# Hybrid attention/HGRN/MoE step: expert weight-slot order and prefetch, first token tile's expert outputs summed on VectorE, TensorE prologue reordered with filler products

A Trainium2 kernel in raw Bass, reviewed for correctness before it was run.

## The reference

~~~python
import jax, jax.numpy as jnp
from jax import lax
import numpy as np
D_MODEL = 1024
BATCH = 1
SEQ = 128
DEPTH = 2
DEC_BATCH = 1
DEC_SEQ = 256
PAST_LEN = 128
GRID_W = 64
N_Q_HEADS = 8
N_KV_HEADS = 2
GQA_GROUP = N_Q_HEADS // N_KV_HEADS
HEAD_DIM = 64
AXIS_DIM = HEAD_DIM // 2
ATTN_WIDTH = N_Q_HEADS * HEAD_DIM
KV_WIDTH = N_KV_HEADS * HEAD_DIM
ROPE_THETA = 10000.0
Q_BLOCK = 128
HGRN_HEADS = 4
HGRN_K = 128
HGRN_V = 128
HGRN_WIDTH = HGRN_HEADS * HGRN_K
HGRN_CHUNK = 64
N_EXPERTS = 16
N_GROUPS = 4
EXPERTS_PER_GROUP = N_EXPERTS // N_GROUPS
TOP_K = 2
D_FF = 512
EPS = 1e-6
IN_WIDTHS = (ATTN_WIDTH, KV_WIDTH, KV_WIDTH, HGRN_WIDTH, HGRN_WIDTH, HGRN_WIDTH, HGRN_WIDTH, HGRN_WIDTH, D_MODEL, D_MODEL)
IN_COLS = ATTN_WIDTH + 2 * KV_WIDTH + 5 * HGRN_WIDTH + 2 * D_MODEL
kernel_name = 'hybrid_gqa_hgrn2_moe_diffusion_step'
F32 = jnp.float32
def split_points():
    pts, acc = [], 0
    for w in IN_WIDTHS[:-1]:
        acc += w
        pts.append(acc)
    return pts
def rms_norm(x, w):
    xf = x.astype(F32)
    y = xf * lax.rsqrt(jnp.mean(xf * xf, axis=-1, keepdims=True) + EPS)
    return (y * w.astype(F32)).astype(x.dtype)
def modulation(silu_cond, w_mod_l, b_mod_l):
    m = silu_cond @ w_mod_l + b_mod_l
    return jnp.split(m[:, None, :], 6, axis=-1)
def modulate(x, w, shift, scale):
    return rms_norm(x, w) * (1 + scale) + shift
def axial_rope_tables(n_tokens):
    rows = n_tokens // GRID_W
    row_ids = jnp.repeat(jnp.arange(rows), GRID_W).astype(F32)
    col_ids = jnp.tile(jnp.arange(GRID_W), rows).astype(F32)
    inv_freq = ROPE_THETA ** (-jnp.arange(0, AXIS_DIM, 2, dtype=F32) / AXIS_DIM)
    ang_r = row_ids[:, None] * inv_freq[None, :]
    ang_c = col_ids[:, None] * inv_freq[None, :]
    ang = jnp.concatenate([ang_r, ang_r, ang_c, ang_c], axis=-1)
    return jnp.cos(ang), jnp.sin(ang)
def apply_axial_rope(x, cos, sin):
    quarter = AXIS_DIM // 2
    def rot_half(u):
        return jnp.concatenate([-u[..., quarter:], u[..., :quarter]], axis=-1)
    rotated = jnp.concatenate([rot_half(x[..., :AXIS_DIM]), rot_half(x[..., AXIS_DIM:])], axis=-1)
    return (x.astype(F32) * cos + rotated.astype(F32) * sin).astype(x.dtype)
def block_attention(q, k, v):
    b, hkv, g, t, hd = q.shape
    nb = t // Q_BLOCK
    qb = q.reshape(b, hkv, g, nb, Q_BLOCK, hd).transpose(3, 0, 1, 2, 4, 5)
    kf, vf = k.astype(F32), v.astype(F32)
    scale = hd ** -0.5
    def one_block(qblk):
        s = jnp.einsum('bhgqd,bhkd->bhgqk', qblk.astype(F32), kf) * scale
        p = jax.nn.softmax(s, axis=-1)
        return jnp.einsum('bhgqk,bhkd->bhgqd', p, vf).astype(q.dtype)
    out = lax.map(one_block, qb)
    return out.transpose(1, 2, 3, 0, 4, 5).reshape(b, hkv * g, t, hd)
def hgrn_chunk_scan(q, k, v, log_f, s0):
    b, h, t, _ = q.shape
    dv = v.shape[-1]
    nc = t // HGRN_CHUNK
    def to_chunks(a):
        return a.reshape(b, h, nc, HGRN_CHUNK, a.shape[-1]).transpose(2, 0, 1, 3, 4).astype(F32)
    incl = jnp.tril(jnp.ones((HGRN_CHUNK, HGRN_CHUNK), dtype=bool))[:, :, None]
    def step(state, blk):
        qc, kc, vc, gc = blk
        bcum = jnp.cumsum(gc, axis=2)
        o_inter = jnp.einsum('bhck,bhkv->bhcv', qc * jnp.exp(bcum), state)
        diff = bcum[:, :, :, None, :] - bcum[:, :, None, :, :]
        decay = jnp.exp(jnp.where(incl, diff, -jnp.inf))
        scores = jnp.einsum('bhtk,bhsk,bhtsk->bhts', qc, kc, decay)
        o_intra = jnp.einsum('bhts,bhsv->bhtv', scores, vc)
        b_last = bcum[:, :, -1:, :]
        k_dec = kc * jnp.exp(b_last - bcum)
        new_state = jnp.exp(b_last[:, :, 0, :])[..., None] * state + jnp.einsum('bhsk,bhsv->bhkv', k_dec, vc)
        return new_state, o_inter + o_intra
    s_final, o = lax.scan(step, s0.astype(F32), (to_chunks(q), to_chunks(k), to_chunks(v), to_chunks(log_f)))
    return o.transpose(1, 2, 0, 3, 4).reshape(b, h, t, dv), s_final
def layer_lower_bounds(lb_logits):
    p = jax.nn.softmax(lb_logits.astype(F32), axis=0)
    return jnp.cumsum(p, axis=0) - p[0:1]
def hgrn_branch(h_q, h_ff, h_fb, h_i, h_g, lb_f, lb_b, hnorm_w, s0_f, s0_b):
    b, t, _ = h_q.shape
    def heads(a, d):
        return a.reshape(b, t, HGRN_HEADS, d).transpose(0, 2, 1, 3)
    q = heads(jax.nn.silu(h_q.astype(F32)), HGRN_K) * (HGRN_K ** -0.5)
    v = heads(h_i.astype(F32), HGRN_V)
    def gates(hf, lb):
        f = lb + (1.0 - lb) * jax.nn.sigmoid(hf.astype(F32))
        return heads(1.0 - f, HGRN_K), heads(jnp.log(f), HGRN_K)
    k_f, lf_f = gates(h_ff, lb_f)
    k_b, lf_b = gates(h_fb, lb_b)
    o_f, s_f = hgrn_chunk_scan(q, k_f, v, lf_f, s0_f)
    def flip(a):
        return jnp.flip(a, axis=2)
    o_b, s_b = hgrn_chunk_scan(flip(q), flip(k_b), flip(v), flip(lf_b), s0_b)
    o = o_f + flip(o_b)
    o = rms_norm(o, hnorm_w) * jax.nn.silu(heads(h_g.astype(F32), HGRN_V))
    o = o.transpose(0, 2, 1, 3).reshape(b, t, HGRN_WIDTH).astype(h_q.dtype)
    return o, s_f, s_b
def token_mixer(h, lw, rope, ctx):
    b, t, _ = h.shape
    a_q, a_k, a_v, h_q, h_ff, h_fb, h_i, h_g, g_attn, g_hgrn = jnp.split(h @ lw['w_in'], split_points(), axis=-1)
    q = rms_norm(a_q.reshape(b, t, N_Q_HEADS, HEAD_DIM), lw['q_norm']).transpose(0, 2, 1, 3)
    k = rms_norm(a_k.reshape(b, t, N_KV_HEADS, HEAD_DIM), lw['k_norm']).transpose(0, 2, 1, 3)
    v = a_v.reshape(b, t, N_KV_HEADS, HEAD_DIM).transpose(0, 2, 1, 3)
    if ctx is None:
        keys, vals = k, v
        s0_f = jnp.zeros((b, HGRN_HEADS, HGRN_K, HGRN_V), F32)
        s0_b = jnp.zeros((b, HGRN_HEADS, HGRN_K, HGRN_V), F32)
    else:
        ctx_k, ctx_v, s0_f, s0_b = ctx
        cos, sin = rope
        q = apply_axial_rope(q, cos, sin)
        k = apply_axial_rope(k, cos, sin)
        keys = jnp.concatenate([k, ctx_k.astype(k.dtype)], axis=2)
        vals = jnp.concatenate([v, ctx_v.astype(v.dtype)], axis=2)
    attn = block_attention(q.reshape(b, N_KV_HEADS, GQA_GROUP, t, HEAD_DIM), keys, vals)
    attn = attn.transpose(0, 2, 1, 3).reshape(b, t, ATTN_WIDTH)
    rec, s_f, s_b = hgrn_branch(h_q, h_ff, h_fb, h_i, h_g, lw['lb_f'], lw['lb_b'], lw['hnorm'], s0_f, s0_b)
    merged = (jax.nn.sigmoid(g_attn) * (attn @ lw['w_br_attn'])
              + jax.nn.sigmoid(g_hgrn) * (rec @ lw['w_br_hgrn']))
    return merged @ lw['w_out'], (k, v, s_f, s_b)
def moe_ffn(h, lw):
    b, t, d = h.shape
    xt = h.reshape(b * t, d)
    scores = jax.nn.sigmoid((xt @ lw['w_router']).astype(F32))
    sel = scores + lw['b_router'].astype(F32)
    grp_score = lax.top_k(sel.reshape(-1, N_GROUPS, EXPERTS_PER_GROUP), TOP_K)[0].sum(-1)
    best = jnp.argmax(grp_score, axis=-1)
    in_group = (jnp.arange(N_EXPERTS) // EXPERTS_PER_GROUP)[None, :] == best[:, None]
    _, idx = lax.top_k(jnp.where(in_group, sel, -jnp.inf), TOP_K)
    w = jnp.take_along_axis(scores, idx, axis=-1)
    w = w / jnp.sum(w, axis=-1, keepdims=True)
    gates = jnp.sum(jax.nn.one_hot(idx, N_EXPERTS, dtype=F32) * w[..., None], axis=1)
    act = jax.nn.silu(jnp.einsum('nd,edf->nef', xt, lw['w_gate'])) * jnp.einsum('nd,edf->nef', xt, lw['w_up'])
    y = jnp.einsum('nef,efd->nd', act * gates[..., None].astype(act.dtype), lw['w_down'])
    return y.reshape(b, t, d)
def run_layer(x, silu_cond, lw, rope, ctx):
    sh1, sc1, g1, sh2, sc2, g2 = modulation(silu_cond, lw['w_mod'], lw['b_mod'])
    out, ctx_tensors = token_mixer(modulate(x, lw['norm1'], sh1, sc1), lw, rope, ctx)
    x = x + g1 * out
    x = x + g2 * moe_ffn(modulate(x, lw['norm2'], sh2, sc2), lw)
    return x, ctx_tensors
def setup_inputs(seed: int = 0) -> dict:
    key = jax.random.key(seed)
    ks = jax.random.split(key, 32)
    def nrm(k, shape, scale=1.0):
        return jax.random.normal(k, shape, F32) * scale
    return {
        'x_prompt': nrm(ks[0], (BATCH, SEQ, D_MODEL)),
        'x_sample': nrm(ks[1], (DEC_BATCH, DEC_SEQ, D_MODEL)),
        'cache_k': nrm(ks[2], (DEC_BATCH, DEPTH, N_KV_HEADS, PAST_LEN, HEAD_DIM)),
        'cache_v': nrm(ks[3], (DEC_BATCH, DEPTH, N_KV_HEADS, PAST_LEN, HEAD_DIM)),
        'state_fwd': nrm(ks[4], (DEC_BATCH, DEPTH, HGRN_HEADS, HGRN_K, HGRN_V), 0.5),
        'state_bwd': nrm(ks[5], (DEC_BATCH, DEPTH, HGRN_HEADS, HGRN_K, HGRN_V), 0.5),
        'c': nrm(ks[6], (DEC_BATCH, D_MODEL)),
        'c_ctx': nrm(ks[7], (D_MODEL,)),
        'norm1_w': 1.0 + nrm(ks[8], (DEPTH, D_MODEL), 0.02),
        'norm2_w': 1.0 + nrm(ks[9], (DEPTH, D_MODEL), 0.02),
        'w_mod': nrm(ks[10], (DEPTH, D_MODEL, 6 * D_MODEL), 0.5 * D_MODEL ** -0.5),
        'b_mod': nrm(ks[11], (DEPTH, 6 * D_MODEL), 0.02),
        'w_in': nrm(ks[12], (DEPTH, D_MODEL, IN_COLS), D_MODEL ** -0.5),
        'q_norm_w': 1.0 + nrm(ks[13], (DEPTH, HEAD_DIM), 0.02),
        'k_norm_w': 1.0 + nrm(ks[14], (DEPTH, HEAD_DIM), 0.02),
        'hgrn_lb_fwd': 1.0 + nrm(ks[15], (DEPTH, HGRN_WIDTH), 0.1),
        'hgrn_lb_bwd': 1.0 + nrm(ks[16], (DEPTH, HGRN_WIDTH), 0.1),
        'hgrn_norm_w': 1.0 + nrm(ks[17], (DEPTH, HGRN_V), 0.02),
        'w_br_attn': nrm(ks[18], (DEPTH, ATTN_WIDTH, D_MODEL), ATTN_WIDTH ** -0.5),
        'w_br_hgrn': nrm(ks[19], (DEPTH, HGRN_WIDTH, D_MODEL), HGRN_WIDTH ** -0.5),
        'w_out': nrm(ks[20], (DEPTH, D_MODEL, D_MODEL), D_MODEL ** -0.5),
        'w_router': nrm(ks[21], (D_MODEL, N_EXPERTS), D_MODEL ** -0.5),
        'b_router': nrm(ks[22], (N_EXPERTS,), 0.01),
        'w_exp_gate': nrm(ks[23], (DEPTH, N_EXPERTS, D_MODEL, D_FF), D_MODEL ** -0.5),
        'w_exp_up': nrm(ks[24], (DEPTH, N_EXPERTS, D_MODEL, D_FF), D_MODEL ** -0.5),
        'w_exp_down': nrm(ks[25], (DEPTH, N_EXPERTS, D_FF, D_MODEL), D_FF ** -0.5),
    }
def reference(x_prompt, x_sample, cache_k, cache_v, state_fwd, state_bwd, c, c_ctx,
              norm1_w, norm2_w, w_mod, b_mod, w_in, q_norm_w, k_norm_w, hgrn_lb_fwd, hgrn_lb_bwd,
              hgrn_norm_w, w_br_attn, w_br_hgrn, w_out, w_router, b_router,
              w_exp_gate, w_exp_up, w_exp_down):
    lb_f_all = layer_lower_bounds(hgrn_lb_fwd)
    lb_b_all = layer_lower_bounds(hgrn_lb_bwd)
    def layer_weights(l):
        return {'norm1': norm1_w[l], 'norm2': norm2_w[l], 'w_mod': w_mod[l], 'b_mod': b_mod[l],
                'w_in': w_in[l], 'q_norm': q_norm_w[l], 'k_norm': k_norm_w[l],
                'lb_f': lb_f_all[l], 'lb_b': lb_b_all[l], 'hnorm': hgrn_norm_w[l],
                'w_br_attn': w_br_attn[l], 'w_br_hgrn': w_br_hgrn[l], 'w_out': w_out[l],
                'w_router': w_router, 'b_router': b_router,
                'w_gate': w_exp_gate[l], 'w_up': w_exp_up[l], 'w_down': w_exp_down[l]}
    silu_ctx = jax.nn.silu(c_ctx)[None, :]
    xp = x_prompt
    ks_out, vs_out, sf_out, sb_out = [], [], [], []
    for l in range(DEPTH):
        xp, (kc, vc, sf, sb) = run_layer(xp, silu_ctx, layer_weights(l), None, None)
        ks_out.append(kc)
        vs_out.append(vc)
        sf_out.append(sf)
        sb_out.append(sb)
    new_cache_k = jnp.stack(ks_out, axis=1)
    new_cache_v = jnp.stack(vs_out, axis=1)
    new_state_fwd = jnp.stack(sf_out, axis=1)
    new_state_bwd = jnp.stack(sb_out, axis=1)
    rope = axial_rope_tables(x_sample.shape[1])
    silu_c = jax.nn.silu(c)
    xs = x_sample
    for l in range(DEPTH):
        ctx = (cache_k[:, l], cache_v[:, l], state_fwd[:, l], state_bwd[:, l])
        xs, _ = run_layer(xs, silu_c, layer_weights(l), rope, ctx)
    return (xp, xs, new_cache_k, new_cache_v, new_state_fwd, new_state_bwd)
_drawn_inputs = setup_inputs
def setup_inputs(seed=0):
    import zlib
    import numpy as np
    out = dict(_drawn_inputs(seed))
    spreads = {}
    factors = {'cache_k': 3.142,
     'state_fwd': 8.0,
     'state_bwd': 8.0,
     'norm1_w': 2.798,
     'q_norm_w': 8.0,
     'k_norm_w': 2.86,
     'hgrn_norm_w': 4.239}
    for name, (base, spread) in spreads.items():
        noise = np.random.default_rng([zlib.crc32(name.encode()), seed]).standard_normal(out[name].shape)
        drawn = base * np.exp(spread * noise) if base else spread * noise
        out[name] = __import__('jax').numpy.asarray(drawn.astype(out[name].dtype))
    for name, factor in factors.items():
        out[name] = (out[name] * factor).astype(out[name].dtype)
    return out
~~~

## The kernel before

This version passed the check below.

Parts that the change does not touch are left out, as marked.

~~~python
from contextlib import ExitStack
import numpy as np
import concourse.bass as bass
from concourse import mybir
F32 = mybir.dt.float32
I32 = mybir.dt.int32
U8 = mybir.dt.uint8
ALU = mybir.AluOpType
ACT = mybir.ActivationFunctionType
AX = mybir.AxisListType
P = 128
D = 1024
KC = D // P
NT = 3
TOK = NT * P
DEPTH = 2
NQ, NKV, HD = 8, 2, 64
HH, HK = 4, 128
SEG = HH * NT
NE, NG, EPG = 16, 4, 4
FF = 512
BLK = 64
EPS = 1e-6
GRID_W = 64
ROPE_THETA = 10000.0
MAX_EXTRA = 12
YROWS = (NE + MAX_EXTRA) * BLK
XROWS = YROWS + BLK
FAR = 10000.0
NLOAD = NE - 2
XS = [len(range(s, NE, 3)) for s in (3, 4, 2)]
IDLE_TURN = 1
YS = [(NE + 1 - b) // 3 for b in range(3)]
MODS = 12
MOD_FIRST = 4
MOD_BEHIND = {"hq": 4, "fb": 6}
MOD_LEV = 8
MOD_ORDER = [0, 2, 1, 3] + list(range(4, DEPTH * MODS))
COL_MODS = [0, 2, 1, 3, 12, 13, 14, 15]
ROW_MODS = [m for m in range(DEPTH * MODS) if m not in COL_MODS]
# ... lines 41 to 49 left out
MIX_UNITS = [mix_units(L) for L in range(DEPTH)]
MIX_SLOTS = 4
NU = [len(u) for u in MIX_UNITS]
UNIT_NO = [{u: n for n, u in enumerate(units)} for units in MIX_UNITS]
LAST_GROUP = {"q": NT - 1, "kv": NT - 1, "hq": HH - 1, "ff": HH - 1, "fb": HH - 1, "i": NT - 1, "g": NT - 1,
# ... lines 55 to 79 left out
GROUPS = [groups(L) for L in range(DEPTH)]
ALL_GROUPS = [(L, g) for L in range(DEPTH) for g in GROUPS[L]]
GROUP_NO = {lg: n for n, lg in enumerate(ALL_GROUPS)}
# ... lines 83 to 89 left out
UNIT_SLOT = [unit_slots(L)[0] for L in range(DEPTH)]
SLOT_LOADS = [[UNIT_SLOT[L].count(s) for s in range(9)] for L in range(DEPTH)]
EXPERT_LOADS = [6] * 2 + [5] * 7
FIRST_EXPERTS = [[4, 5] + sorted(range(MIX_SLOTS), key=lambda s: unit_slots(L)[1][s]) for L in range(DEPTH)]
def held_before(L, n):
    return max(i for i in range(n) if UNIT_SLOT[L][i] == UNIT_SLOT[L][n])
ATT_STEPS = 4 * NT
ATT_AT = {g: k for k, g in enumerate([("hq", 3)] + [("ff", h) for h in range(HH)] + [("fb", h) for h in range(HH)]
                                     + [("i", t) for t in range(NT)] + [("g", 0), ("g", 1)])}
NLEV = 7
LEV_STEPS = NLEV + 1
LEV_TILES = LEV_STEPS * NT
O_BANK = (6, 7, 2)
SMALL_LOADS = 16 * 13
# ... lines 104 to 106 left out
YB = [Y0, Y0, 1]
C_ID, C_TRI, C_ONE, C_IOTA, C_E64, C_OB, C_BEFORE, C_COS, C_SIN, C_SEL = 0, 128, 256, 384, 448, 464, 480, 496, 624, 752
C_SUM = 784
NCONST = 800
def shape_constants():
# ... lines 112 to 128 left out
    sign = np.tile(np.repeat([-1.0, 1.0], 16), 2).astype(np.float32)
# ... lines 130 to 139 left out
def build(nc, a, o):
    y_prompt, y_sample, new_k, new_v, new_sf, new_sb = o
    mod_scr = nc.dram_tensor("mod_scr", [DEPTH, MODS, 2, 512], F32, kind="Internal").ap()
    part_scr = nc.dram_tensor("part_scr", [2, 4, 2, 512], F32, kind="Internal").ap()
    y_scr = nc.dram_tensor("y_scr", [YROWS, D], F32, kind="Internal").ap()
    x_scr = nc.dram_tensor("x_scr", [XROWS, D], F32, kind="Internal").ap()
    with ExitStack() as ctx:
        def sb(name, shape, dt=F32):
            return ctx.enter_context(nc.sbuf_tensor(name, shape, dt))
        def sem(name):
            return ctx.enter_context(nc.semaphore(name))
# ... lines 151 to 188 left out
        S = ring[:, 4:6, :].rearrange("p a b -> p (a b)")
        Q = S[:, 0:1536].rearrange("p (t c) -> p t c", t=NT)
# ... lines 191 to 196 left out
        PT = S[:, 7168:7936].rearrange("p (u k) -> p u k", u=2)
        AT = S[:, 1536:3072].rearrange("p (s t) -> p s t", s=SEG)
        E = [S[:, 3072:4608], S[:, 4608:6144]]
        orow = E[1].rearrange("p (t c) -> p t c", t=NT)
        MB = modb[:, 0:2].rearrange("p a b c -> p (a b c)")
        attnT = MB[:, 0:1536].rearrange("p (r t) -> p r t", r=4)
        W = [S[:, 6144:7680], MB[:, 1536:3072]]
        LR = (E, W)
# ... lines 205 to 221 left out
        def g(n):
            off[0] += n
            assert off[0] <= 9240
            return gen[:, off[0] - n:off[0]]
        Pm = g(NT * 2 * BLK).rearrange("p (t e s) -> p t e s", t=NT, e=2)
        lastP = Pm.rearrange("p t e s -> p t (e s)")
        xrow = [g(512) for _ in range(3)]
        xT01 = g(2 * KC * BLK).rearrange("p (e k s) -> p e k s", e=2, k=KC)
        xT = [xT01[:, 0], xT01[:, 1], g(KC * BLK).rearrange("p (k s) -> p k s", k=KC)]
        gsil, actb = g(256), g(256)
        aT = brow[:, :, :].rearrange("p l (a s) -> p (l a) s", a=2)
        ysb = [g(512), g(512), gen[:, 7704:8216]]
        xrow_o = g(512)
        aT_o = aT
        y_o = g(512)
        small = mparts[:, :, :, :].rearrange("p u q i -> p (u q i)")
        taken = [0]
        def gs_(n):
            taken[0] += n
            assert taken[0] <= 256
            return small[:, taken[0] - n:taken[0]]
        posm = gs_(NT * NE).rearrange("p (t e) -> p t e", t=NT)
        rlog = y_o[:, 0:TOK]
        sc, sel, rank, top, oh0, oh1, selm, pos, t48, idxa = [ysb[0][:, NT * NE * i:NT * NE * (i + 1)] for i in range(10)]
        cmp1, cmp2 = gsil[:, 0:192], actb[:, 0:192]
        gsum, grank, gb = gs_(12), gs_(12), gs_(12)
        cnt, novf, ovs, ob = gs_(16), gs_(16), gs_(16), gs_(16)
# ... lines 249 to 258 left out
        pG = [ctx.enter_context(nc.psum_tensor(f"pG{i}", [P, 512], F32)) for i in range(2)]
        pS = ctx.enter_context(nc.psum_tensor("pS", [P, 2, 512], F32))
        pX = [ctx.enter_context(nc.psum_tensor(f"pX{i}", [P, 512], F32)) for i in range(4)]
# ... lines 262 to 397 left out
        block = ctx.enter_context(nc.Block())
        def loads_before(L, s):
            return sum(SLOT_LOADS[l][s] + EXPERT_LOADS[s] for l in range(L))
        def landed_n(L, name):
            n = UNIT_NO[L][name]
            s = UNIT_SLOT[L][n]
            return s, 16 * (loads_before(L, s) + UNIT_SLOT[L][:n].count(s) + 1)
        def landed_e(L, s, p):
            return 16 * (loads_before(L, s) + SLOT_LOADS[L][s]) + (p + 1) * 16
        def slots_of(e):
            if e < 2:
                return 3 * e, 3 * e + 1, 3 * e + 2
            return (9, 6, 7) if e == 2 else tuple((3 * (e % 3) + i - 1) % 9 for i in range(3))
        def nth_load(e, i):
            return e // 3 - 1 if e > 2 and slots_of(e)[i] == 8 else e // 3
        def rows_of(w, k):
            return w[:, :].rearrange("p (k n) -> p k n", k=k)
        def gate_and_up(e):
            sg, su, _ = slots_of(e)
            wg = [rows_of(weights[sg], KC)[:, k, :] for k in range(KC)] if sg < 9 else \
                [rows_of(x, 4)[:, k, :] for x in spare for k in range(4)]
            return wg, [rows_of(weights[su], KC)[:, k, :] for k in range(KC)]
        def down_of(e):
            return rows_of(weights[slots_of(e)[2]], 4)
        def gno(L, name):
            return GROUP_NO[L, name]
        EVAC = {
# ... lines 425 to 449 left out
        def _(sp):
# ... lines 451 to 459 left out
            def unit(L, name):
# ... lines 461 to 471 left out
                else:
# ... lines 473 to 475 left out
                    src = a["w_in"][L].rearrange("(k p) n -> p k n", p=P)[:, :, c0:c0 + width]
                sp.dma_start(dst, src).then_inc(landed[s], 16)
            def expert(L, e, s, part):
                if part < 2:
                    src = a[("w_exp_gate", "w_exp_up")[part]][L, e, :, :].rearrange("(p k) n -> p (k n)", p=P)
                    dst = weights[s]
                else:
                    src = a["w_exp_down"][L, e, :, :].rearrange("(a p c) n -> p a (c n)", a=2, p=P)
                    dst = weights[s].rearrange("p (a m) -> p a m", a=2)
                return sp.dma_start(dst, src).then_inc(landed[s], 16)
            def token_rows(row, dst, s):
                sp.dma_start(dst, x_scr[row * BLK:(row + 1) * BLK, :].rearrange("r (h c) -> (r h) c", h=2)).then_inc(s, 16)
            def count_further(e):
                sp.reg_add(ov, ov, sp.value_load(nov[0:1, bass.ds(e, 1)], min_val=0, max_val=5))
            def further_done(e, gate_and_up=False):
                count_further(e)
                sp.wait_ge(v_pe, sp.snap(ov) * 4 + (V0 - 2 if gate_and_up else V0))
            def mod_pair(j, hf):
                for i in range(2):
                    c0 = 512 * j + 1024 * i
                    sp.dma_start(pair_of(j)[:, 4 * hf:4 * hf + 4, 512 * i:512 * (i + 1)],
                                 a["w_mod"][0].rearrange("(k p) n -> p k n", p=P)[:, 4 * hf:4 * hf + 4, c0:c0 + 512]
                                 ).then_inc((landed[2 * j + hf], pair_in[2 * j + hf])[i], 16)
            def q_half(hf):
                sp.dma_start(first_q[:, 4 * hf:4 * hf + 4, :],
                             a["w_in"][0].rearrange("(k p) n -> p k n", p=P)[:, 4 * hf:4 * hf + 4, 0:512]
                             ).then_inc(first_q_in[hf], 16)
            for L in range(DEPTH):
                for n, name in enumerate(MIX_UNITS[L]):
# ... lines 505 to 511 left out
                    elif L > 0:
                        if n == 0:
                            sp.wait_ge(e_down, L * NE - 2)
                            further_done(NE - 3)
                            sp.wait_ge(yg_in[0], 32 * L)
                        if n == 1:
                            sp.wait_ge(e_down, L * NE)
                            count_further(NE - 2)
                            further_done(NE - 1)
                            sp.wait_ge(yg_in[NT - 1], 32 * L)
                    unit(L, name)
                    if (L, name) == (0, ("ff", 0)):
# ... lines 524 to 545 left out
                sp.wait_ge(x_mid, 2 * NT * (L + 1))
                for hf in range(2):
                    sp.dma_start(spare[hf], a["w_exp_gate"][L, 2, :, :].rearrange("(p h k) n -> p h (k n)", p=P, h=2)[:, hf, :]
                                 ).then_inc(spare_in, 16)
                sp.wait_ge(u_ready, 2 * (L + 1))
                sp.wait_ge(shift_turned, L + 1)
                expert(L, 2, 6, 1)
                sp.wait_ge(rt_log, 2 * (L + 1))
                sp.wait_ge(sq_done, NT * (2 * L + 2))
                expert(L, 2, 7, 2)
                sp.wait_ge(route_ready, L + 1)
                sp.wait_ge(e_gather, 2 * (L + 1))
                sp.wait_ge(x_put, 16 * 2 * NT * (L + 1))
                if L > 0:
                    sp.wait_ge(y_all, L)
                    sp.wait_ge(e_xTp, NLOAD * L)
                token_rows(NE, xrow_o, xo_first)
                token_rows(2, xrow[2], x_got[2])
                expert(L, 3, 8, 0)
                token_rows(3, xrow[0], x_got[0])
                token_rows(4, xrow[1], x_got[1])
                def behind(p, c, ahead=0):
                    n = L * NE + c + 1
                    follow = [(c + (3 * 3 + i + ahead) // 3, (i + ahead) % 3) for i in range(3)]
                    sp.wait_ge(e_gate, p * 3 + n)
                    further_done(p * 3 + c, gate_and_up=True)
                    if c != 2:
                        e, part = follow[0]
                        expert(L, p * 3 + e, slots_of(e)[part], part)
                    e, part = follow[1]
                    sp.wait_ge(e_up, p * 3 + n)
                    expert(L, p * 3 + e, slots_of(e)[part], part)
                    e, part = follow[2]
                    sp.wait_ge(e_down, p * 3 + n)
                    sp.wait_ge(v_pe, sp.snap(ov) * 4 + V0)
                    expert(L, p * 3 + e, slots_of(e)[part], part)
                for c in range(3):
                    behind(0, c, 1 if c < 2 else 0)
                with sp.Fori(0, 3) as p:
                    for c in range(3, 6):
                        behind(p, c)
                sp.wait_ge(e_gate, L * NE + NE - 3)
                further_done(NE - 4, gate_and_up=True)
                expert(L, NE - 1, slots_of(NE - 1)[0], 0)
                sp.wait_ge(e_up, L * NE + NE - 3)
                expert(L, NE - 1, slots_of(NE - 1)[1], 1)
                sp.wait_ge(e_down, L * NE + NE - 3)
                sp.wait_ge(v_pe, sp.snap(ov) * 4 + V0)
                s = slots_of(NE - 1)[2]
                src = a["w_exp_down"][L, NE - 1, :, :].rearrange("(a p c) n -> p a (c n)", a=2, p=P)
                for hf in range(2):
                    sp.dma_start(weights[s][:, 2048 * hf:2048 * (hf + 1)], src[:, hf, :]
                                 ).then_inc((down_half, landed[s])[hf], 16)
                sp.wait_ge(mod_stored, 16 * (L + 1))
                for cnd in range(2):
# ... lines 601 to 611 left out
        def _(pool):
# ... lines 613 to 619 left out
            def load_mod(L, v, dst, s):
                for cnd in range(2):
                    src = bc(mod_scr[L, 2 * v:2 * v + 2, cnd, :], [P, 2, 512], 0)
                    pool.dma_start(modb[:, dst, cnd, :].rearrange("p (a n) -> p a n", a=2), src).then_inc(s, 16)
            def mean_root(s, n, stat0, width, done):
                pool.wait_ge(s, n)
                return pool.tensor_tensor(stat[:, stat0:stat0 + width], stat[:, stat0:stat0 + width],
                                          half[:, 0:width], ALU.pow).then_inc(done, 1)
            pool.wait_ge(zeroed, 1)
            for L in range(DEPTH):
                pool.dma_start(brow[0:6 * D // P, L, :], a["b_mod"][L].rearrange("(r c) -> r c", c=P)).then_inc(layer_in, 16)
            for L in range(DEPTH):
                for t in range(NT):
                    mean_root(ms_done, 2 * NT * L + t + 1, t, 1, rstd_done)
                if L == 0:
                    pool.wait_ge(landed[3], 16)
                    for n, (dst, name, w) in enumerate(((qnw, "q_norm_w", HD), (knw, "k_norm_w", HD), (hnw, "hgrn_norm_w", HK))):
                        for l in range(DEPTH):
# ... lines 638 to 655 left out
                for n in range(2 * NT):
# ... lines 657 to 666 left out
                    if t > 0:
# ... lines 668 to 670 left out
                        A = scratch[:, 0:HD * heads].rearrange("p (h d) -> p h d", h=heads)
                        B = scratch[:, 512:512 + HD * heads].rearrange("p (h d) -> p h d", h=heads)
# ... lines 673 to 724 left out
                                   modb[:, 0, 1, :].rearrange("p (c k) -> p c k", k=KC), 1.0, None, ALU.mult
                                   ).then_inc(shift_turned, 1)
                for t in range(NT):
                    mean_root(ms_done, NT * (2 * L + 1) + t + 1, t, 1, rstd_done)
                pool.wait_ge(h_ready, NT * (2 * L + 2))
                pool.wait_ge(x_zero, X0)
                pool.wait_ge(route_ready, L + 1)
                for t in range(NT):
                    for c in range(2):
                        pool.indirect_dma_start(x_scr[:, :], bass.IndirectOffsetOnAxis(ap=idx[:, c, t:t + 1], axis=0),
                                                hrow[:, t, :], None).then_inc(x_put, 16)
                pool.wait_ge(y_all, L + 1)
                pool.wait_ge(landed[0], landed_e(L, 0, NE // 3))
                for t in range(NT):
                    for c in range(2):
                        pool.indirect_dma_start(results[:, t, c, :], None, y_scr[:, :],
                                                bass.IndirectOffsetOnAxis(ap=idx[:, c, t:t + 1], axis=0)
                                                ).then_inc(yg_in[t], 16)
        @block.scalar
        def _(act):
            def sync_group(L, name):
                act.wait_ge(group, gno(L, name) + 1)
                return bank[gno(L, name) % 2]
            act.sem_inc(e_silu, 1)
            act.sem_inc(e_y, 1)
# ... lines 750 to 769 left out
            def parts_store(m):
# ... lines 771 to 773 left out
                act.dma_start(part_scr[b].rearrange("q c n -> (q c) n"),
                              modb[0:P:16, 2, 0, 512 * b:512 * (b + 1)]).then_inc(part_out[b], 16)
            def parts_load(m):
                b = m % 2
# ... lines 778 to 857 left out
            for L in range(DEPTH):
# ... lines 859 to 964 left out
                def expert_of(p, c, load=True, first=False):
                    n = p * 3 + (L * NE + c)
                    b = c % 3
                    act.wait_ge(e_gate, n + 1)
                    act.wait_ge(e_act, n + 1)
                    act.activation(gsil, bank[2][:, 0:256], ACT.Silu).then_inc(e_silu, 1)
                    if first and c == 2:
                        further_blocks(c)
                    act.wait_ge(e_down, n + 1)
                    act.wait_ge(e_ydma[b], p * 32 + ((c // 3 + L * YS[b]) * 32 + YB[b]))
                    act.copy(ysb[b], bank[1]).then_inc(e_y, 1)
                    act.wait_ge(e_y, n + 2)
                    for hf in range(2):
                        act.dma_start(y_scr[bass.ds(p * (3 * BLK) + c * BLK, BLK), 512 * hf:512 * (hf + 1)],
                                      ysb[b][BLK * hf:BLK * (hf + 1), :]).then_inc(e_ydma[b], 16)
                    if load:
                        act.wait_ge(e_xTp, p * 3 + (NLOAD * L + c))
# ... lines 982 to 986 left out
                def further_blocks(e):
                    more = act.value_load(nov[0:1, bass.ds(e, 1)], min_val=0, max_val=5)
                    with act.If(more > 0):
                        with act.Fori(0, more):
# ... lines 991 to 997 left out
                            for hf in range(2):
                                act.dma_start(y_scr[bass.ds(row, BLK), 512 * hf:512 * (hf + 1)],
                                              y_o[BLK * hf:BLK * (hf + 1), :]).then_inc(v_dma, 16)
                            act.reg_add(further, further, 1)
                            act.reg_add(further_l, further_l, 1)
# ... lines 1003 to 1010 left out
                n = L * NE + NE - 1
                act.wait_ge(e_gate, n + 1)
                act.wait_ge(e_act, n + 1)
                act.activation(gsil, bank[2][:, 0:256], ACT.Silu).then_inc(e_silu, 1)
                for j in range(3):
                    act.wait_ge(e_ydma[j], 32 * YS[j] * (L + 1) + YB[j])
                act.wait_ge(v_dma, act.snap(further) * 32 + Y0)
                act.wait_ge(xo_got, act.snap(further) * 16 + 1)
                act.sem_inc(y_all, 1)
                act.wait_ge(e_down, n + 1)
                act.copy(ysb[0], bank[1]).then_inc(e_y, 1)
        @block.vector
        def _(dve):
# ... lines 1024 to 1068 left out
            def hT_half(n, t):
                dve.wait_ge(hT_made, 2 * NT * n + 2 * t + 1)
                dve.tensor_copy(hT[:, 0:4, t * P:(t + 1) * P],
                                bank[2 + 2 * t].rearrange("p (k t) -> p k t", k=4)).then_inc(hT_v, 1)
            def mod_cols(m):
                l, v, k0 = m // MODS, m % MODS // 2, 4 * (m % 2)
# ... lines 1075 to 1092 left out
            def norm1_rows(L, t):
                dve.wait_ge(rstd_done, 2 * NT * L + t + 1)
                dve.tensor_scalar(hrow[:, t, :], xs[:, t, :], stat[:, t:t + 1], None, ALU.mult).then_inc(h_ready, 1)
            def norm1_out(L, t):
                cnd = min(t, 1)
                dve.wait_ge(hT_made, 2 * NT * 2 * L + 2 * t + 1)
                for k in range(4):
                    ins = dve.tensor_scalar(hT[:, k, t * P:(t + 1) * P],
                                            bank[2 + 2 * t][:, P * k:P * (k + 1)],
                                            modT[:, L, 1, k, cnd:cnd + 1], modT[:, L, 0, k, cnd:cnd + 1],
                                            ALU.mult, ALU.add)
                ins.then_inc(hT_v, 1)
            def gated(L, t, hf):
                half = slice(512 * hf, 512 * (hf + 1))
                dve.wait_ge(gate2_in, 16 * 2 * (L + 1))
                dve.wait_ge(y_sum, 2 * NT * L + 2 * t + hf + 1)
                link(dve.tensor_tensor(y_gated[:, half], bank[2 + 2 * t + hf], modb[:, 2, min(t, 1), half], ALU.mult))
            def into_x(t, hf):
                half = slice(512 * hf, 512 * (hf + 1))
                ins = dve.tensor_tensor(xs[:, t, half], xs[:, t, half], y_gated[:, half], ALU.add)
                if hf == 1:
                    ins.then_inc(x_done, 1)
            def combine(L, t):
                for hf in range(2):
                    gated(L, t, hf)
                    into_x(t, hf)
            def norm2_mean(L, t):
                dve.wait_ge(sq_done, NT * (2 * L + 1) + t + 1)
                dve.tensor_scalar(stat[:, t:t + 1], stat[:, t:t + 1], 1.0 / D, EPS, ALU.mult,
# ... lines 1122 to 1197 left out
            for L in range(DEPTH):
# ... lines 1199 to 1434 left out
                def activated(n):
                    dve.wait_ge(e_up, n + 1)
                    dve.wait_ge(e_silu, n + 2)
                    dve.tensor_tensor(by_pairs(actb), pairs(bank[3][:, 0:256]), pairs(gsil),
                                      ALU.mult).then_inc(e_act, 1)
                    dve.wait_ge(e_aTp, n + 1)
                    dve.tensor_copy(aT_dst(aT), aT_src(5)).then_inc(e_aT, 1)
                def expert_of(p, c, turned=True):
                    activated(p * 3 + (L * NE + c))
                    if turned:
# ... lines 1445 to 1447 left out
                def further_blocks(e, x):
                    more = dve.value_load(nov[0:1, bass.ds(e, 1)], min_val=0, max_val=5)
                    with dve.If(more > 0):
                        with dve.Fori(0, more):
                            b = dve.snap(further)
                            dve.wait_ge(v_pe, b * 4 + 4)
                            dve.tensor_copy(xT_view(x), xT_src(7)).then_inc(v_dve, 1)
                            dve.wait_ge(v_pe, b * 4 + 5)
                            dve.wait_ge(v_act, b + 1)
                            dve.tensor_tensor(by_pairs(actb), pairs(bank[7][:, 0:256]), pairs(gsil),
                                              ALU.mult).then_inc(v_dve, 1)
                            dve.wait_ge(v_pe, b * 4 + 6)
                            dve.tensor_copy(aT_dst(aT_o), aT_src(6)).then_inc(v_dve, 1)
                            dve.wait_ge(v_pe, b * 4 + 7)
                            dve.wait_ge(v_dma, b * 32 + Y0)
                            dve.tensor_copy(y_o, bank[7]).then_inc(v_dve, 1)
                            dve.reg_add(further, further, 1)
                link(dve.tensor_tensor(t48, sc, selm, ALU.mult))
# ... lines 1466 to 1478 left out
                dve.tensor_tensor(P3, P3, bc(wlast, [P, NT, 2 * BLK], 2), ALU.mult).then_inc(last_onehot, 1)
                expert_of(0, 0, False)
                dve.wait_ge(last_turned, L + 1)
                dve.tensor_copy(lastP, bank[0][:, 0:NT * P].rearrange("p (t n) -> p t n", t=NT)).then_inc(last_weights, 1)
                for c in range(1, 3):
                    expert_of(0, c)
                with dve.Fori(0, 4) as p:
                    for c in range(3, 6):
                        expert_of(p, c)
                further_blocks(NE - 1, xT[1])
                dve.wait_ge(e_ydma[1], 32 * YS[1] * (L + 1) + YB[1])
                for c in range(2):
                    for t in range(NT):
                        ins = dve.tensor_scalar(diag[c][t], ident, wgt[:, c, t:t + 1], None, ALU.mult)
                ins.then_inc(diag_ready, 1)
                activated(L * NE + NE - 1)
            for t in range(NT):
                combine(DEPTH - 1, t)
        @block.tensor
        def _(pe):
            def transpose(out, in_, n=P):
                return pe.transpose(out, in_, ident[0:n, 0:n])
            def unit_in(L, name):
                s, n = landed_n(L, name)
                pe.wait_ge(landed[s], n)
                if name[0] in ("wba", "wbh"):
                    return ring[:, s, :].rearrange("p (k n) -> p k n", k=4)
                return ring[:, s, :].rearrange("p (k n) -> p k n", k=KC)
            def bank_read(n):
# ... lines 1508 to 1517 left out
            def mod(L, m):
# ... lines 1519 to 1530 left out
                finish_group(ins)
            def mod_pair(j, before_second):
                banks = []
                for hf in range(2):
                    if hf == 1:
                        before_second()
                    pe.wait_ge(landed[2 * j + hf], 16)
                    pe.wait_ge(pair_in[2 * j + hf], 16)
                    for i in range(2):
# ... lines 1540 to 1552 left out
                        if hf == 1:
                            finish_group(ins)
            def first_q_products(t, hf):
                for k in range(4 * hf, 4 * hf + 4):
                    ins = pe.matmul(bank[2 + 2 * t], hT[:, k, t * P:(t + 1) * P], first_q[:, k, :],
# ... lines 1558 to 1579 left out
            def cols(L, name, w, c0, src, nk):
# ... lines 1581 to 1583 left out
                finish_group(ins)
            def norm_turn(n, t):
                pe.wait_ge(h_ready, NT * n + t + 1)
                turned_rows(t)
            def turned_rows(t):
                for hf in range(2):
# ... lines 1590 to 1592 left out
                    ins.then_inc(hT_made, 1)
            def idle_products(n, b):
                for _ in range(n):
                    pe.matmul(bank[b], ident, const[:, 0:512], start=True, stop=True)
            def logits(L, t):
                pe.wait_ge(hT_v, NT * (2 * L + 1) + t + 1)
                pe.wait_ge(hT_a, NT * (2 * L + 1) + t + 1)
                dst = bank[2][:, P * t:P * (t + 1)] if t < NT - 1 else bank[6][:, 0:P]
# ... lines 1601 to 1676 left out
            def gather01(dst, hf):
# ... lines 1678 to 1681 left out
                return ins
            def down64(dst, x, w, half=None):
                for k in range(4):
                    if half is not None and k in half:
                        pe.wait_ge(*half[k])
                    for hf in range(2):
                        ins = pe.matmul(dst[64 * hf:64 * hf + 64, :], x[:, k, :], w[:, k, 512 * hf:512 * (hf + 1)],
# ... lines 1689 to 1694 left out
            def outputs_summed(L, t, u):
                if u == 0:
                    pe.wait_ge(yg_in[t], 32 * (L + 1))
                for i in range(2):
                    ins = pe.matmul(bank[2 + 2 * t + u], diag[i][t], results[:, t, i, 512 * u:512 * (u + 1)],
                                    start=False, stop=(i == 1))
                ins.then_inc(y_sum, 1)
            further = pe.alloc_register("pe_further")
            pe.reg_mov(further, 0)
            pe.sem_inc(v_pe, V0)
            pe.wait_ge(setup_in, 16 * 6)
            pe.wait_ge(prow_silu, 1)
            transpose(bank[2][:, 0:48], prow[:, :], 48).then_inc(prow_T, 1)
            pe.wait_ge(cst_ready, 1)
            for L in range(DEPTH):
                if L == 0:
                    idle_products(3, 7)
                    mod_pair(0, lambda: [norm_turn(0, t) for t in range(NT)])
                    for m in MOD_ORDER[0:2]:
                        mod_cols(0, m)
                    pe.wait_ge(first_q_in[0], 16)
                    for t in range(NT - 1):
                        pe.wait_ge(hT_v, t + 1)
                        first_q_products(t, 0)
                    mod_pair(1, lambda: None)
                    pe.wait_ge(hT_v, NT)
                    first_q_products(NT - 1, 0)
                    for m in MOD_ORDER[2:4]:
                        mod_cols(0, m)
                    pe.wait_ge(first_q_in[1], 16)
                    for t in range(NT):
                        pe.wait_ge(hT_a, t + 1)
                        first_q_products(t, 1).then_inc(first_q_done, 1)
                w = None
                if L > 0:
                    norm_turn(2 * L, 0)
                    outputs_summed(L - 1, NT - 1, 1)
                for t in range(NT if L > 0 else 0):
                    pe.wait_ge(hT_v, NT * 2 * L + t + 1)
                    pe.wait_ge(hT_a, NT * 2 * L + t + 1)
                    if w is None:
# ... lines 1736 to 1869 left out
                pe.wait_ge(e_xT01, 2 * (L + 1))
                def expert_of(p, c, turned=True):
                    n = p * 3 + (L * NE + c)
                    b = c % 3
                    sg, su, sd = slots_of(c)
                    wg, wu = gate_and_up(c)
                    if sg < 9:
                        pe.wait_ge(landed[sg], p * 16 + landed_e(L, sg, nth_load(c, 0)))
                    else:
                        pe.wait_ge(spare_in, 32 * (L + 1))
                    pe.wait_ge(e_silu, n + 1)
                    block64(bank[2], None, xT[b], wg, None).then_inc(e_gate, 1)
                    pe.wait_ge(landed[su], p * 16 + landed_e(L, su, nth_load(c, 1)))
                    pe.wait_ge(e_act, n + 1)
                    block64(None, bank[3], xT[b], None, wu).then_inc(e_up, 1)
                    if turned:
                        pe.wait_ge(x_got[(b + 1) % 3], p * 16 + 16 * (XS[(b + 1) % 3] * L + (c + 2) // 3))
# ... lines 1887 to 1891 left out
                    pe.wait_ge(e_aT, n + 1)
                    pe.wait_ge(landed[sd], p * 16 + landed_e(L, sd, nth_load(c, 2)))
                    pe.wait_ge(e_y, n + 1)
                    down64(bank[1], aT, down_of(c)).then_inc(e_down, 1)
                    pe.wait_ge(route_ready, L + 1)
                    further_blocks(p * 3 + c, c, xT[b])
                    if turned:
                        pe.wait_ge(e_xT, p * 3 + (NLOAD * L + c))
                def further_blocks(e, c, x, before=()):
# ... lines 1901 to 1903 left out
                    with pe.If(more > 0):
                        for i in before:
                                pe.wait_ge(landed[slots_of(c)[i]], landed_e(L, slots_of(c)[i], nth_load(c, i)))
                        with pe.Fori(0, more):
                            done = pe.snap(further)
                            pe.wait_ge(xo_first, 16 * (L + 1))
                            pe.wait_ge(xo_got, done * 16 + 1)
                            pe.wait_ge(v_dve, done * 4 + 1)
                            turn(bank[7], xrow_o, 4).then_inc(v_pe, 1)
                            pe.wait_ge(v_dve, done * 4 + 2)
                            block64(bank[6], None, x, wg, None).then_inc(v_gate, 1)
                            block64(None, bank[7], x, None, wu).then_inc(v_pe, 1)
                            pe.wait_ge(v_dve, done * 4 + 3)
                            turn(bank[6], actb, 2).then_inc(v_pe, 1)
                            pe.wait_ge(v_dve, done * 4 + 4)
                            down64(bank[7], aT_o, wd).then_inc(v_pe, 1)
                            pe.reg_add(further, further, 1)
                def last_expert():
# ... lines 1922 to 1925 left out
                    further_blocks(e, e, xT[1], range(3))
                    pe.wait_ge(landed[sg], landed_e(L, sg, nth_load(e, 0)))
                    pe.wait_ge(e_silu, n + 1)
                    block64(bank[2], None, xT[0], wg, None).then_inc(e_gate, 1)
                    pe.wait_ge(landed[su], landed_e(L, su, nth_load(e, 1)))
                    pe.wait_ge(e_act, n + 1)
                    block64(None, bank[3], xT[0], None, wu).then_inc(e_up, 1)
                    pe.wait_ge(e_act, n + 2)
                    turn(bank[5], actb, 2).then_inc(e_aTp, 1)
                    pe.wait_ge(e_aT, n + 1)
                    pe.wait_ge(e_y, n + 1)
                    down64(bank[1], aT, down_of(e), {0: (down_half, 16 * (L + 1)),
                                                     2: (landed[sd], landed_e(L, sd, nth_load(e, 2)))}).then_inc(e_down, 1)
                    pe.wait_ge(last_weights, L + 1)
                    pe.wait_ge(e_y, n + 2)
                    for t in range(NT):
                        for u in range(2):
                            pe.matmul(bank[2 + 2 * t + u], lastP[64 * u:64 * u + 64, t, :],
                                      ysb[0][64 * u:64 * u + 64, :], start=True, stop=False)
                    pe.wait_ge(diag_ready, L + 1)
                    for t in range(NT):
                        for u in range(2 if L + 1 == DEPTH or t < NT - 1 else 1):
                            outputs_summed(L, t, u)
                expert_of(0, 0, False)
                pe.wait_ge(last_onehot, L + 1)
                for t in range(NT):
                    ins = transpose(bank[0][:, P * t:P * (t + 1)], Pm[:, t, :, :].rearrange("p e s -> p (e s)"))
                ins.then_inc(last_turned, 1)
                for c in range(1, 3):
                    expert_of(0, c)
                with pe.Fori(0, 4) as p:
                    for c in range(3, 6):
                        expert_of(p, c)
                last_expert()
_INS = ["x_prompt", "x_sample", "cache_k", "cache_v", "state_fwd", "state_bwd", "c", "c_ctx", "norm1_w", "norm2_w",
        "w_mod", "b_mod", "w_in", "q_norm_w", "k_norm_w", "hgrn_lb_fwd", "hgrn_lb_bwd", "hgrn_norm_w", "w_br_attn",
        "w_br_hgrn", "w_out", "w_router", "b_router", "w_exp_gate", "w_exp_up", "w_exp_down"]
_OUTS = [(1, P, D), (1, 2 * P, D), (1, DEPTH, NKV, P, HD), (1, DEPTH, NKV, P, HD),
         (1, DEPTH, HH, HK, HK), (1, DEPTH, HH, HK, HK)]
def kernel(**inputs):
# ... lines 1966 to 1971 left out
    def given(name, a):
        arrays[f"in_{name}_dram"] = a
        aps[name] = nc.dram_tensor(f"in_{name}_dram", a.shape, _mybir.dt.from_np(a.dtype), kind="ExternalInput").ap()
# ... lines 1975 to 1979 left out
    outs = [nc.dram_tensor(f"out_{i}_dram", s, F32, kind="ExternalOutput").ap() for i, s in enumerate(_OUTS)]
# ... lines 1981 to 1984 left out
~~~

## The change

The change starts expert 3's gate and up loads as soon as expert 0 frees slots 0 and 1, and keeps slot 8 for its down weights. The first token tile's two gathered expert rows are now weighted and summed on VectorE into `first_sum`, so TensorE keeps only the last expert's share of that tile. In the prologue, the row transposes move behind the first modulation pair, and `idle_products` fill the gaps so that the PE clock stays warm.

~~~diff
--- before.py
+++ after.py
@@ -230,11 +230,11 @@
         xT = [xT01[:, 0], xT01[:, 1], g(KC * BLK).rearrange("p (k s) -> p k s", k=KC)]
         gsil, actb = g(256), g(256)
         aT = brow[:, :, :].rearrange("p l (a s) -> p (l a) s", a=2)
         ysb = [g(512), g(512), gen[:, 7704:8216]]
-        xrow_o = g(512)
+        first_sum = g(1024)
+        xrow_o, y_o = first_sum[:, 0:512], first_sum[:, 512:1024]
         aT_o = aT
-        y_o = g(512)
         small = mparts[:, :, :, :].rearrange("p u q i -> p (u q i)")
         taken = [0]
         def gs_(n):
             taken[0] += n
@@ -406,11 +406,11 @@
             return 16 * (loads_before(L, s) + SLOT_LOADS[L][s]) + (p + 1) * 16
         def slots_of(e):
             if e < 2:
                 return 3 * e, 3 * e + 1, 3 * e + 2
-            return (9, 6, 7) if e == 2 else tuple((3 * (e % 3) + i - 1) % 9 for i in range(3))
+            return (9, 6, 7) if e == 2 else ((0, 1, 8), (2, 3, 4), (5, 6, 7))[e % 3]
         def nth_load(e, i):
-            return e // 3 - 1 if e > 2 and slots_of(e)[i] == 8 else e // 3
+            return e // 3 - 1 if slots_of(e)[i] == 8 else e // 3
         def rows_of(w, k):
             return w[:, :].rearrange("p (k n) -> p k n", k=k)
         def gate_and_up(e):
             sg, su, _ = slots_of(e)
@@ -554,16 +554,24 @@
                 sp.wait_ge(sq_done, NT * (2 * L + 2))
                 expert(L, 2, 7, 2)
                 sp.wait_ge(route_ready, L + 1)
                 sp.wait_ge(e_gather, 2 * (L + 1))
+                sp.wait_ge(e_gate, L * NE + 1)
+                further_done(0, gate_and_up=True)
+                expert(L, 3, 0, 0)
                 sp.wait_ge(x_put, 16 * 2 * NT * (L + 1))
                 if L > 0:
                     sp.wait_ge(y_all, L)
                     sp.wait_ge(e_xTp, NLOAD * L)
                 token_rows(NE, xrow_o, xo_first)
                 token_rows(2, xrow[2], x_got[2])
-                expert(L, 3, 8, 0)
+                sp.wait_ge(e_up, L * NE + 1)
+                expert(L, 3, 1, 1)
                 token_rows(3, xrow[0], x_got[0])
+                expert(L, 3, 8, 2)
+                sp.wait_ge(e_down, L * NE + 1)
+                sp.wait_ge(v_pe, sp.snap(ov) * 4 + V0)
+                expert(L, 4, 2, 0)
                 token_rows(4, xrow[1], x_got[1])
                 def behind(p, c, ahead=0):
                     n = L * NE + c + 1
                     follow = [(c + (3 * 3 + i + ahead) // 3, (i + ahead) % 3) for i in range(3)]
@@ -578,10 +586,10 @@
                     e, part = follow[2]
                     sp.wait_ge(e_down, p * 3 + n)
                     sp.wait_ge(v_pe, sp.snap(ov) * 4 + V0)
                     expert(L, p * 3 + e, slots_of(e)[part], part)
-                for c in range(3):
-                    behind(0, c, 1 if c < 2 else 0)
+                behind(0, 1, 1)
+                behind(0, 2)
                 with sp.Fori(0, 3) as p:
                     for c in range(3, 6):
                         behind(p, c)
                 sp.wait_ge(e_gate, L * NE + NE - 3)
@@ -733,9 +741,9 @@
                     for c in range(2):
                         pool.indirect_dma_start(x_scr[:, :], bass.IndirectOffsetOnAxis(ap=idx[:, c, t:t + 1], axis=0),
                                                 hrow[:, t, :], None).then_inc(x_put, 16)
                 pool.wait_ge(y_all, L + 1)
-                pool.wait_ge(landed[0], landed_e(L, 0, NE // 3))
+                pool.wait_ge(landed[1], landed_e(L, 1, NE // 3))
                 for t in range(NT):
                     for c in range(2):
                         pool.indirect_dma_start(results[:, t, c, :], None, y_scr[:, :],
                                                 bass.IndirectOffsetOnAxis(ap=idx[:, c, t:t + 1], axis=0)
@@ -1101,13 +1109,21 @@
                                             bank[2 + 2 * t][:, P * k:P * (k + 1)],
                                             modT[:, L, 1, k, cnd:cnd + 1], modT[:, L, 0, k, cnd:cnd + 1],
                                             ALU.mult, ALU.add)
                 ins.then_inc(hT_v, 1)
+            def first_outputs(L):
+                dve.wait_ge(yg_in[0], 32 * (L + 1))
+                link(dve.tensor_scalar(first_sum, results[:, 0, 0, :], wgt[:, 0, 0:1], None, ALU.mult))
+                link(dve.scalar_tensor_tensor(first_sum, results[:, 0, 1, :], wgt[:, 1, 0:1], first_sum, ALU.mult, ALU.add))
             def gated(L, t, hf):
                 half = slice(512 * hf, 512 * (hf + 1))
                 dve.wait_ge(gate2_in, 16 * 2 * (L + 1))
                 dve.wait_ge(y_sum, 2 * NT * L + 2 * t + hf + 1)
-                link(dve.tensor_tensor(y_gated[:, half], bank[2 + 2 * t + hf], modb[:, 2, min(t, 1), half], ALU.mult))
+                y = bank[2 + 2 * t + hf]
+                if t == 0:
+                    link(dve.tensor_tensor(y_gated[:, half], y, first_sum[:, half], ALU.add))
+                    y = y_gated[:, half]
+                link(dve.tensor_tensor(y_gated[:, half], y, modb[:, 2, min(t, 1), half], ALU.mult))
             def into_x(t, hf):
                 half = slice(512 * hf, 512 * (hf + 1))
                 ins = dve.tensor_tensor(xs[:, t, half], xs[:, t, half], y_gated[:, half], ALU.add)
                 if hf == 1:
@@ -1487,12 +1503,13 @@
                         expert_of(p, c)
                 further_blocks(NE - 1, xT[1])
                 dve.wait_ge(e_ydma[1], 32 * YS[1] * (L + 1) + YB[1])
                 for c in range(2):
-                    for t in range(NT):
+                    for t in range(1, NT):
                         ins = dve.tensor_scalar(diag[c][t], ident, wgt[:, c, t:t + 1], None, ALU.mult)
                 ins.then_inc(diag_ready, 1)
                 activated(L * NE + NE - 1)
+                first_outputs(L)
             for t in range(NT):
                 combine(DEPTH - 1, t)
         @block.tensor
         def _(pe):
@@ -1708,18 +1725,21 @@
             pe.wait_ge(cst_ready, 1)
             for L in range(DEPTH):
                 if L == 0:
                     idle_products(3, 7)
-                    mod_pair(0, lambda: [norm_turn(0, t) for t in range(NT)])
+                    mod_pair(0, lambda: idle_products(3, 7))
+                    idle_products(5, 7)
+                    norm_turn(0, 0)
                     for m in MOD_ORDER[0:2]:
                         mod_cols(0, m)
+                    for t in range(1, NT):
+                        norm_turn(0, t)
                     pe.wait_ge(first_q_in[0], 16)
-                    for t in range(NT - 1):
+                    for t in range(NT):
                         pe.wait_ge(hT_v, t + 1)
                         first_q_products(t, 0)
                     mod_pair(1, lambda: None)
-                    pe.wait_ge(hT_v, NT)
-                    first_q_products(NT - 1, 0)
+                    idle_products(2, 7)
                     for m in MOD_ORDER[2:4]:
                         mod_cols(0, m)
                     pe.wait_ge(first_q_in[1], 16)
                     for t in range(NT):
@@ -1939,12 +1959,14 @@
                     pe.wait_ge(last_weights, L + 1)
                     pe.wait_ge(e_y, n + 2)
                     for t in range(NT):
                         for u in range(2):
-                            pe.matmul(bank[2 + 2 * t + u], lastP[64 * u:64 * u + 64, t, :],
-                                      ysb[0][64 * u:64 * u + 64, :], start=True, stop=False)
+                            ins = pe.matmul(bank[2 + 2 * t + u], lastP[64 * u:64 * u + 64, t, :],
+                                            ysb[0][64 * u:64 * u + 64, :], start=True, stop=(t == 0))
+                            if t == 0:
+                                ins.then_inc(y_sum, 1)
                     pe.wait_ge(diag_ready, L + 1)
-                    for t in range(NT):
+                    for t in range(1, NT):
                         for u in range(2 if L + 1 == DEPTH or t < NT - 1 else 1):
                             outputs_summed(L, t, u)
                 expert_of(0, 0, False)
                 pe.wait_ge(last_onehot, L + 1)
~~~

## The check

The check is the build for the chip, then a run in the instruction-level simulator with its race detector on. The run must end, and the outputs must be finite and agree with the reference within bounds. The ways it can end:

A. it passes
B. a data race: two accesses to the same memory (SBUF, PSUM or DRAM) that nothing orders, a PSUM bank conflict among them
C. a semaphore race: a wait that different increments can meet, or an increment or clear that is not ordered with a wait and can change what the wait sees
D. deadlock or hang: instructions wait on each other for ever, whether the build finds the cycle, the simulator stops, or the run times out
E. NaN or inf turns up in an output or on the way
F. wrong values: finite, but they differ from the reference by more than the check allows
G. a read of memory that was never written or still holds another tile's data, or an access out of bounds
H. the build refuses the kernel: no space, an operand or instruction that the hardware rules do not allow, or a check of the builder such as low-precision accumulation
I. the chip stops the program with an error

## The review, before the run

**Slot renumbering.** Experts 3, 6, 9, 12 and 15 now use slots (0, 1, 8).
- Slots 0 and 1 still get six loads and slot 8 five, so `EXPERT_LOADS` holds.
- `nth_load` gives 1, 1, 0 for expert 3 and 5, 5, 4 for expert 15. The Fori step of 16 per trip matches.
- Each reload of slots 0, 1 and 8 waits for the same operand of the earlier expert. The last expert's set is still {0, 1, 8}, so `results` and the next layer's units see no new overlap.
- The pool wait moves to `landed[1]`, which is still expert 15's up load. Safe.

**`first_sum` over `xrow_o` and `y_o`.** ACT waits `v_dma` and `xo_got` before `y_all`. The pool then gathers, and DVE waits `yg_in[0]`, so stores and prefetches are ordered before the write.
- `xo_first` is awaited only when some expert overflows. With 768 assignments over 16 blocks of 64, that is nearly certain.
- The next layer's `token_rows(NE, xrow_o, xo_first)` follows `x_put`, which follows the combine. Safe.

**`y_sum` counts.** Tile 0 now gets its two increments from the `lastP` matmuls, with `stop=(t == 0)`. Tiles 1 and 2 keep theirs, so there are still six per layer in the same order. The `diag` loop starts at 1 on both sides. Safe.

**SP order, doubtful.** `further_done(0, gate_and_up=True)` now stands before `token_rows(NE, xrow_o, xo_first)`. If expert 0 has more than 64 tokens, SP waits for `v_pe` at `V0 + 2` or more. PE's further block waits `pe.wait_ge(xo_first, 16 * (L + 1))`, and SP has not issued that DMA. This is a data-dependent cycle. The mean count is 48, so it has perhaps one chance in four over two layers.

**Prologue, least trusted.** Eight banks exist. The modulation groups use 0 and 1. `norm1_out` reads the first feature half of tile t from `bank[2 + 2 * t]`. The second halves, which ACT evacuates under `hT_a`, must then be in 3, 5 and 7.

The first two fillers on bank 7 precede `norm_turn(0, 2)` and are harmless. The new `idle_products(2, 7)` after `mod_pair(1, ...)` is not. Bank 7 then holds tile 2's transposed features 512 to 1023.

ACT needs the second-half shift and scale to modulate them. Those are m = 1 and 3, and `mod_cols` for `MOD_ORDER[2:4]` comes after the filler. The filler, `pe.matmul(bank[b], ident, const[:, 0:512], start=True, stop=True)`, overwrites the whole bank before ACT can read it. The old code had no filler there.

This overwrite is probably not reported as a race. PE is in order, and ACT's read follows `mod_cols`, so every access is ordered. Only the content is wrong. The ACT body is not shown; an early raw copy would make it a race instead.

**What the wrong content does.** `const[:, 0:512]` holds the identity, triangle and ones, then the iota (presumably 0 to 63) and `C_E64` (probably 64·e, up to 960). The last 128 columns become feature block k = 7 of tile 2.
- Scaled by norm1 (about 2.8) and projected with weights of std 1/32 over 128 features, a token with value v gets gate logits of std about v.
- Logits below -104 are certain. In fp32 the sigmoid is then 0.
- The layer-0 lower bound is exactly 0, so log f is -inf. A decay difference on it can give NaN.
- If the elided gate code clamps or uses a softplus form, the values stay finite and y_sample is simply far off.

**Other prologue points.** `hT_made` still counts in tile order. All three `first_q_products(t, 0)` still wait for their own `hT_v`. DVE and ACT are unchanged here and need `hT_made` in order.

Chances: A 13%, B 5%, C 1%, D 18%, E 39%, F 20%, G 2%, H 1%, I 1%.

Forecast: E

## The result

The version produced NaN or inf.

~~~text
NonfiniteError: dt.float32@hT_gen_set+4608:[[12312, 128], [1, 1536]]_acted has 6035 nonfinite elements, 3.069559733072917%
~~~

## The repair

A later version passed the same check. Against the failing version:

~~~diff
--- before.py
+++ after.py
@@ -1732,19 +1732,18 @@
                     for m in MOD_ORDER[0:2]:
                         mod_cols(0, m)
                     for t in range(1, NT):
                         norm_turn(0, t)
                     pe.wait_ge(first_q_in[0], 16)
                     for t in range(NT):
                         pe.wait_ge(hT_v, t + 1)
                         first_q_products(t, 0)
                     mod_pair(1, lambda: None)
-                    idle_products(2, 7)
                     for m in MOD_ORDER[2:4]:
                         mod_cols(0, m)
                     pe.wait_ge(first_q_in[1], 16)
                     for t in range(NT):
                         pe.wait_ge(hT_a, t + 1)
                         first_q_products(t, 1).then_inc(first_q_done, 1)
                 w = None
                 if L > 0:
                     norm_turn(2 * L, 0)
~~~

## Why

The fault is one added line in the TensorE prologue, after `mod_pair(1, lambda: None)`: `idle_products(2, 7)`. Its body is `pe.matmul(bank[b], ident, const[:, 0:512], start=True, stop=True)`. It multiplies by the identity, so it replaces all of bank 7 with columns 0 to 511 of `const`.

At that moment bank 7 holds live data. `norm_turn(0, 2)` has turned tile 2's rows into two banks. VectorE reads the first feature half from `bank[2 + 2 * t]`, which is bank 6. The second half belongs in bank 7, by the `bank[2 + 2 * t + u]` pattern; the body of `turned_rows` is left out.

The second half should not have been consumed yet, although ScalarE's code for it is left out. Its modulation needs shift and scale for feature chunks 4 to 7. By `l, v, k0 = m // MODS, m % MODS // 2, 4 * (m % 2)` those come from m = 1 and m = 3, which are `MOD_ORDER[2:4]`. TensorE issues them after the filler. ScalarE then modulates filler values as chunks 4 to 7 of tile 2, and `first_q_products(t, 1)` and the later projections use them.

The last 128 columns of the filler start at `C_IOTA` and include the 16 from `C_E64`. If those hold 0 to 63 and multiples of 64, a token with value v gets gate logits with a standard deviation near v: 128 features, weights of 1/32, norm1 near 2.8. Very negative logits follow. In layer 0 the lower bound is exactly 0, so a sigmoid that underflows makes log f infinite.

The tool's counts are compatible with this but do not prove it. Its row of 12312 elements matches 3072 for `hT` (8 × 384) plus the 9240 allowed for `gen`. The flagged region of 1536 columns can be 4 heads × 384 tokens, as the per-head gate groups suggest. 6035 of 196608 is the printed 3.07 percent. If so, and if all lie in tile 2, that is 9 percent of its 65536 entries, or about twelve full token columns.

The repair deletes only that line and puts nothing in its place. Bank 7 then keeps its transposes until ScalarE has read them. This cures the fault: the overwriting instruction is gone, and no check is relaxed. The other prologue fillers, `idle_products(3, 7)` and `idle_products(5, 7)`, stay. They are harmless because they come before `norm_turn(0, 2)`.

The new slot order, `first_sum`, the moved `y_sum` increments and the new SP order are the same in the failing and the passing version, so they did not cause the result.

The evidence does not settle which computation produced the first nonfinite value, since the ScalarE gate code and the values in `const` are left out. One hazard also remains. SP executes `further_done(0, gate_and_up=True)` before `token_rows(NE, xrow_o, xo_first)`, while TensorE's overflow block waits for `xo_first`. By the lines shown, an overflow of expert 0 would lock the two. The passing run contains this order, so its inputs evidently did not trigger it; an input that does was not run.

## On a chip

Yes: a chip would compute with the same wrong bank contents, because a first matmul of a group overwrites the PSUM data it addresses and TensorE's PSUM writes land in issue order (the Trainium skill, "PSUM — Partial Sum Buffer"). Nothing shown says that the chip would stop for it, so the likely outcome is non-finite or wrong outputs without an error. No chip run is shown.

## The review in hindsight

The review was right on line, mechanism and letter. The deciding step was to ask what bank 7 held at each filler: "The new `idle_products(2, 7)` after `mod_pair(1, ...)` is not", followed by the argument that `mod_cols` for `MOD_ORDER[2:4]` must come before ScalarE can read. It also expected that the ordered accesses would not be reported as a race, and the reported failure was the non-finite value.

One real weakness lies in the choice between E and F. It rested on the contents of `const`, which the review called "presumably" and "probably" known, and on gate code left out above. Even so it wrote "Logits below -104 are certain". The iota guess alone supports that, but it stays a guess. The path through log f fits the message, though the tool does not name the activation.

The deadlock it priced at 18 percent did not occur. The repaired version keeps the same SP order and passes, so on these inputs the condition was not met.

## What to carry to other kernels

A filler matmul issued only to keep the PE clock warm is a real write to its PSUM bank, here of all 512 columns. For each one, find the earlier writes to that bank, open accumulation groups included, and every read that consumes them, and check that each read is ordered before the filler. When transposes move past other work, repeat the check for every filler on the same bank: the same call can be harmless before the bank is filled and destructive after. A race detector need not object, because write, overwrite and read can all be ordered and only the contents be wrong.
